# A change to a kernel

A Trainium2 kernel in Tile. Each change is traced through the code before it is run; then its result is given, and at the end why.

## The inputs

From the reference program:

~~~python
D_MODEL = 1024
BATCH = 1
SEQ = 256
DEPTH = 2
GRID_W = 64
N_GROUPS = 4
GROUP_W = D_MODEL // N_GROUPS
NA_HEADS = 4
NA_HEAD_DIM = GROUP_W // NA_HEADS
WIN_H = 8
WIN_W = 16
RWKV_HEADS = 4
RWKV_HEAD_DIM = GROUP_W // RWKV_HEADS
DECAY_LORA = 32
AAA_LORA = 32
GATE_LORA = 64
LN_X_EPS = 64e-5
POOL_GROUPS = 4
POOL_CH = GROUP_W // POOL_GROUPS
POOL_WINDOWS = (2, 4, 8, 16)
CONV_K = 3
FFN_DIM = 7 * D_MODEL // 2
N_EXPERTS = 8
TOP_K = 2
EXPERT_FFN = 7 * D_MODEL // 2
MOE_BLOCK = 256
N_DENSE = (DEPTH + 1) // 2
N_MOE = DEPTH // 2
RMS_EPS = 1e-6
RW_SHIFT_W = 3 * GROUP_W + DECAY_LORA + AAA_LORA
IN_W = 3 * GROUP_W + RW_SHIFT_W + GATE_LORA + GROUP_W + 3 * GROUP_W
kernel_name = 'hybrid_parallel_groups_encoder'
_drawn_inputs = setup_inputs
def setup_inputs(seed: int = 0) -> dict:
    key = jax.random.key(seed)
    keys = iter(jax.random.split(key, 32))
    def nrm(shape, std):
        return std * jax.random.normal(next(keys), shape, jnp.float32)
    def unif(shape, lo, hi):
        return jax.random.uniform(next(keys), shape, jnp.float32, lo, hi)
    G, L = GROUP_W, DEPTH
    return {
        'x': nrm((BATCH, SEQ, D_MODEL), 1.0),
        'c': nrm((BATCH, D_MODEL), 1.0),
        'ada_w': nrm((L, D_MODEL, 6 * D_MODEL), 0.5 * D_MODEL ** -0.5),
        'ada_b': nrm((L, 6 * D_MODEL), 0.02),
        'norm_g': 1.0 + nrm((L, 4, D_MODEL), 0.05),
        'w_in': nrm((L, D_MODEL, IN_W), D_MODEL ** -0.5),
        'w_out': nrm((L, N_GROUPS * G, D_MODEL), (N_GROUPS * G) ** -0.5),
        'na_rpb': nrm((L, NA_HEADS, 2 * WIN_H - 1, 2 * WIN_W - 1), 0.05),
        'rw_mu': unif((L, 2, RW_SHIFT_W), 0.0, 1.0),
        'rw_w0': unif((L, 2, G), -6.0, -1.0),
        'rw_w2': nrm((L, 2, DECAY_LORA, G), 0.5 * DECAY_LORA ** -0.5),
        'rw_a0': nrm((L, 2, G), 0.1),
        'rw_a2': nrm((L, 2, AAA_LORA, G), 0.5 * AAA_LORA ** -0.5),
        'rw_k_k': 0.85 + nrm((L, G), 0.05),
        'rw_k_a': 1.0 + nrm((L, G), 0.05),
        'rw_r_k': nrm((L, RWKV_HEADS, RWKV_HEAD_DIM), 0.1),
        'rw_lnx_w': 1.0 + nrm((L, G), 0.05),
        'rw_lnx_b': nrm((L, G), 0.02),
        'rw_g2': nrm((L, GATE_LORA, G), GATE_LORA ** -0.5),
        'pool_w': nrm((L, POOL_GROUPS, POOL_CH, POOL_CH), POOL_CH ** -0.5),
        'pool_scale': 1.0 + nrm((L, G), 0.1),
        'conv_w': nrm((L, CONV_K, G), CONV_K ** -0.5),
        'ffn_w1': nrm((N_DENSE, D_MODEL, FFN_DIM), D_MODEL ** -0.5),
        'ffn_w3': nrm((N_DENSE, D_MODEL, FFN_DIM), D_MODEL ** -0.5),
        'ffn_w2': nrm((N_DENSE, FFN_DIM, D_MODEL), FFN_DIM ** -0.5),
        'router_w': nrm((N_MOE, D_MODEL, N_EXPERTS), D_MODEL ** -0.5),
        'moe_w1': nrm((N_MOE, N_EXPERTS, D_MODEL, EXPERT_FFN), D_MODEL ** -0.5),
        'moe_w3': nrm((N_MOE, N_EXPERTS, D_MODEL, EXPERT_FFN), D_MODEL ** -0.5),
        'moe_w2': nrm((N_MOE, N_EXPERTS, EXPERT_FFN, D_MODEL), EXPERT_FFN ** -0.5),
    }
def setup_inputs(seed=0):
    import zlib
    import numpy as np
    out = dict(_drawn_inputs(seed))
    spreads = {}
    factors = {'na_rpb': 5.584, 'rw_w2': 4.566, 'rw_a0': 2.911, 'rw_lnx_w': 3.311, 'rw_lnx_b': 8.0}
    for name, (base, spread) in spreads.items():
        noise = np.random.default_rng([zlib.crc32(name.encode()), seed]).standard_normal(out[name].shape)
        drawn = base * np.exp(spread * noise) if base else spread * noise
        out[name] = __import__('jax').numpy.asarray(drawn.astype(out[name].dtype))
    for name, factor in factors.items():
        out[name] = (out[name] * factor).astype(out[name].dtype)
    return out
~~~

## The kernel

This version passes the check below. Parts that the changes do not touch are left out, as marked.

~~~python
from contextlib import ExitStack
import numpy as np
import concourse.bass as bass
import concourse.tile as tile
from concourse import mybir
from concourse._compat import with_exitstack
F32 = mybir.dt.float32
F32R = mybir.dt.float32r
U8 = mybir.dt.uint8
I32 = mybir.dt.int32
U32 = mybir.dt.uint32
AF = mybir.ActivationFunctionType
OP = mybir.AluOpType
AX = mybir.AxisListType
PSUM = bass.MemoryType.PSUM
T = 256
D = 1024
KB = D // 128
RMS_EPS = 1e-6
LN_X_EPS = 64e-5
DECAY = -0.6065306597126334
NE = 8
FFN_IT = 14
EXP_IT = 7
WINDOWS = (2, 4, 8, 16)
SH_M, SC_M, GT_M, SH_F, SC_F, GT_F = range(6)
_PC = [("mu", 14), ("w0", 4), ("a0", 4), ("kk", 2), ("ka", 2), ("rk", 2), ("lnw", 2), ("lnb", 2),
       ("ps", 2), ("cw", 6), ("ng", 32), ("ab", 48)]
PCO = {}
_o = 0
for _n, _w in _PC:
    PCO[_n] = _o
    _o += _w
NPC = _o
_CST = [("ident", 128), ("i2", 64), ("bones", 128), ("bones64", 128), ("m1", 256), ("m3", 128),
        ("rst", 512), ("x2", 64), ("xt2", 128), ("pinv", 512), ("iota", 128), ("tris", 128),
        ("ones", 128)]
CSO = {}
_o = 0
for _n, _w in _CST:
    CSO[_n] = (_o, _w)
    _o += _w
NCST = _o
NLV = 5
def _constants():
    c = {}
    p = np.arange(128)
    s = p % 64
    h = p // 64
    t = np.arange(64)
    c["ident"] = np.eye(128)
    c["i2"] = (s[:, None] == t[None]) * 1.0
    bo = (h[:, None] == h[None]) * 1.0
    c["bones"] = bo
    c["bones64"] = bo / 64.0
    m1 = np.zeros((128, 2, 2, 64))
    m1[:, 0, 0] = s[:, None] < t
    m1[:, 0, 1] = s[:, None] <= t
    m1[:, 1, 0] = s[:, None] > t
    m1[:, 1, 1] = s[:, None] >= t
    c["m1"] = m1.reshape(128, -1)
    m3 = np.zeros((128, 2, 64))
    m3[:, 0] = t[None] < s[:, None]
    m3[:, 1] = t[None] > s[:, None]
    c["m3"] = m3.reshape(128, -1)
    tt = np.arange(T)
    r = np.zeros((128, 2, T))
    r[:, 0] = (tt % 64 != 0)
    r[:, 1] = (tt % 64 != 63)
    c["rst"] = r.reshape(128, -1)
    c["x2"] = (s[:, None] // 2 == t[None] // 2) * 1.0
    c["xt2"] = (p[:, None] // 2 == p[None] // 2) * 1.0
    pi = np.zeros((128, 2, T))
    for g, w in enumerate(WINDOWS):
        lo = np.clip(tt - w // 2, 0, T)
        hi = np.clip(tt - w // 2 + w, 0, T)
        pi[(g % 2) * 64:(g % 2) * 64 + 64, g // 2] = 1.0 / (hi - lo)
    c["pinv"] = pi.reshape(128, -1)
    c["iota"] = np.broadcast_to(p[None], (128, 128))
    c["tris"] = (p[:, None] < p[None]) * 1.0
    c["ones"] = np.ones((128, 128))
    cst = np.concatenate([np.asarray(c[n], np.float32) for n, _ in _CST], axis=1)
    lx = np.zeros((128, NLV, 2, 64))
    lt = np.zeros((128, NLV, 2, 2, 64))
    for l in range(NLV):
        b = 2 << l
        sb, tb = s[:, None] // b, t[None] // b
        up = (sb % 2 == 0) & (tb == sb + 1)
        dn = (sb % 2 == 1) & (tb == sb - 1)
        lx[:, l, 0] = up
        lx[:, l, 1] = dn
        for hh in range(2):
            same = (h == hh)[:, None]
            lt[:, l, 0, hh] = dn & same
            lt[:, l, 1, hh] = up & same
    msk = np.concatenate([lx.reshape(128, -1), lt.reshape(128, -1)], axis=1).astype(np.float32)
    return np.ascontiguousarray(cst), np.ascontiguousarray(msk)
@with_exitstack
def kernel_body(ctx, tc, x, cc, cst, msk, ada, pcol, lora, poolw, rpb, win, winl, wout,
                               ffn, router, moe, out, stop=None):
    nc = tc.nc
    pe, act, dve, pool = nc.tensor, nc.scalar, nc.vector, nc.gpsimd
    per = ctx.enter_context(tc.tile_pool(name="per", bufs=1))
    wp = ctx.enter_context(tc.tile_pool(name="wp", bufs=2))
    psum = ctx.enter_context(tc.tile_pool(name="psum", bufs=4, space=PSUM))
    def pa(name="pa"):
        return psum.tile([128, 512], F32, name=name, tag="A", bufs=4)
    def pb(name="pb"):
        return psum.tile([128, 512], F32, name=name, tag="B", bufs=4)
    cs = per.tile([128, NCST], F32, name="cs")
    mk = per.tile([128, NLV * 6 * 64], U8, name="mk")
    xr = per.tile([128, 2, D], F32, name="xr")
    ccol = per.tile([128, KB], F32, name="ccol")
    csil = per.tile([128, KB], F32, name="csil")
    pcs = [per.tile([128, NPC], F32, name=f"pcs{l}") for l in range(2)]
    mods = [per.tile([128, 6, KB], F32, name=f"mods{l}") for l in range(2)]
    gcol = [per.tile([128, 4, KB], F32, name=f"gcol{l}") for l in range(2)]
    epsc = per.tile([128, 3], F32, name="epsc")
    gtB = per.tile([128, D], F32, name="gtB")
    rt = per.tile([128, KB, NE], F32, name="rt")
    nc.sync.dma_start(ccol, cc)
    nc.sync.dma_start(xr, x)
    act.dma_start(cs, cst)
    act.dma_start(pcs[0], pcol[0])
    pool.dma_start(pcs[1], pcol[1])
    pool.dma_start(rt, router)
    dve.memset(epsc[:, 0:1], RMS_EPS)
    dve.memset(epsc[:, 1:2], LN_X_EPS)
    def C(n):
        o, w = CSO[n]
        return cs[:, o:o + w]
    ident = C("ident")
    ones = C("ones")
    def P(l, n, i=0, w=1):
        return pcs[l][:, PCO[n] + i:PCO[n] + i + w]
    act.activation(csil, ccol, AF.Silu)
    def mm(o, a, b, start=True, stop=True):
        pe.matmul(o, a, b, start=start, stop=stop)
    def mm3(o, ah, al, bh, bl, start, stop):
        pe.matmul(o, ah, bh, start=start, stop=False)
        pe.matmul(o, ah, bl, start=False, stop=False)
        pe.matmul(o, al, bh, start=False, stop=stop)
    def raw_chunk(src, w=2048):
        raw = wp.tile([128, 2048], F32, name="raw", tag="raw", bufs=3)
        nc.sync.dma_start(raw[:, :w], src)
        return raw
    def chunk(src, w=2048):
        raw = raw_chunk(src, w)
        hi = wp.tile([128, 2048], F32R, name="whi", tag="hi", bufs=2)
        lo = wp.tile([128, 2048], F32R, name="wlo", tag="lo", bufs=2)
        act.activation(hi[:, :w], raw[:, :w], AF.Copy)
        dve.tensor_sub(lo[:, :w], raw[:, :w], hi[:, :w].bitcast(F32))
        return hi, lo
    def split(hi, lo, src):
        act.activation(hi, src, AF.Copy)
        dve.tensor_sub(lo, src, hi.bitcast(F32))
    def bcast_col(dst, col):
        for hf in range(2):
            p = pb("bc")
            for j in range(4):
                mm(p[:, j * 128:(j + 1) * 128],
                   col[:, 4 * hf + j:4 * hf + j + 1].to_broadcast([128, 128]), ident)
            act.activation(dst[:, hf * 512:(hf + 1) * 512], p, AF.Copy)
    def ada_vec(l, v):
        acc = per.tile([128, D], F32, name="acc", tag="acc", bufs=1)
        for ch in range(4):
            raw = raw_chunk(ada[l, v, ch])
            for j in range(2):
                k = 2 * ch + j
                s = raw[:, j * D:(j + 1) * D]
                if k == 0:
                    dve.tensor_scalar(acc, s, csil[:, 0:1], None, op0=OP.mult)
# ... lines 173 to 185 left out
    def rsqrt_small(dst, src, scale, eps):
        act.activation(dst, src, AF.Ln, scale=scale, bias=eps)
        act.activation(dst, dst, AF.Exp, scale=-0.5)
    def rstd_of(parts):
        n = len(parts[0])
        ss = per.tile([128, 2, 2], F32, name="ss", tag="ss", bufs=2)
        rs = per.tile([128, 2], F32, name="rs", tag="rs", bufs=2)
        for tb in range(2):
            for i, ap in enumerate(parts[tb]):
                j = per.tile([128, D], F32, name="junk", tag="junk", bufs=1)
                act.activation(j[:, :ap.shape[-1]], ap, AF.Square, accum_out=ss[:, tb, i:i + 1])
        if n == 2:
            dve.tensor_add(rs, ss[:, :, 0], ss[:, :, 1])
            rsqrt_small(rs, rs, 1.0 / D, epsc[:, 0:1])
        else:
            rsqrt_small(rs, ss[:, :, 0], 1.0 / D, epsc[:, 0:1])
        return rs
    def new_h():
        hh = per.tile([128, KB * T], F32R, name="hhi", tag="hhi", bufs=1)
        hl = per.tile([128, KB * T], F32R, name="hlo", tag="hlo", bufs=1)
        return hh, hl
    def h_transposed(l, w, v_sh):
        hh, hl = new_h()
        hh = hh.rearrange("p (k t) -> p k t", k=KB)
        hl = hl.rearrange("p (k t) -> p k t", k=KB)
        rs = rstd_of([[xr[:, 0, :]], [xr[:, 1, :]]])
        dg = per.tile([128, 2, 128], F32, name="dg", tag="dg", bufs=1)
        for tb in range(2):
            dve.tensor_scalar(dg[:, tb, :], ident, rs[:, tb:tb + 1], None, op0=OP.mult)
        for k2 in range(KB // 2):
            p = pb("ht").rearrange("p (j t) -> p j t", j=2)
            for j in range(2):
                k = 2 * k2 + j
                for tb in range(2):
                    mm(p[:, j, tb * 128:(tb + 1) * 128], xr[:, tb, k * 128:(k + 1) * 128], dg[:, tb, :])
            hf = per.tile([128, 2, T], F32, name="hf", tag="hf", bufs=2)
            for j in range(2):
                k = 2 * k2 + j
                act.activation(hf[:, j, :], p[:, j, :], AF.Identity, scale=gcol[l][:, w, k:k + 1],
                               bias=mods[l][:, v_sh, k:k + 1])
            dve.tensor_copy(hh[:, 2 * k2:2 * k2 + 2, :], hf)
            dve.tensor_sub(hl[:, 2 * k2:2 * k2 + 2, :], hf, hh[:, 2 * k2:2 * k2 + 2, :].bitcast(F32))
        return hh, hl
    def residual(ys):
        rs = rstd_of(ys)
        for tb in range(2):
            n = len(ys[tb])
            w = D // n
            for i in range(n):
                sl = slice(i * w, (i + 1) * w)
                t = per.tile([128, D], F32, name="junk", tag="junk", bufs=1)
                dve.scalar_tensor_tensor(t[:, :w], ys[tb][i], rs[:, tb:tb + 1], gtB[:, sl],
                                         op0=OP.mult, op1=OP.mult)
                dve.tensor_add(xr[:, tb, sl], xr[:, tb, sl], t[:, :w])
    def mixer(l, fillers):
        with ExitStack() as st:
            mp = st.enter_context(tc.tile_pool(name=f"mix{l}", bufs=1))
            def s2(name, w=512):
                return mp.tile([128, 576], F32, name=name, tag="s2", bufs=10)[:, 0:w]
            def s4(name):
                return mp.tile([128, 1024], F32, name=name, tag="s4", bufs=11)
            lr = mp.tile([128, 5, T], F32, name="lr")
            pw = mp.tile([128, 2, 128], F32, name="pw")
            zr = mp.tile([128, 7, T + 2], F32, name="zr")
            act.dma_start(lr, lora[l])
            act.dma_start(pw, poolw[l])
            omu = mp.tile([128, 14], F32, name="omu")
            hw0 = mp.tile([128, 4], F32, name="hw0")
            ha0 = mp.tile([128, 4], F32, name="ha0")
            oka = mp.tile([128, 2], F32, name="oka")
            pool.memset(zr[:, :, 0:1], 0.0)
            pool.memset(zr[:, :, T + 1:T + 2], 0.0)
            dve.tensor_scalar(omu, P(l, "mu", 0, 14), -1.0, 1.0, op0=OP.mult, op1=OP.add)
            dve.tensor_scalar(hw0, P(l, "w0", 0, 4), 0.5, None, op0=OP.mult)
            dve.tensor_scalar(ha0, P(l, "a0", 0, 4), 0.5, None, op0=OP.mult)
            dve.tensor_scalar(oka, P(l, "ka", 0, 2), -1.0, 1.0, op0=OP.mult, op1=OP.add)
            hh, hl = h_transposed(l, 0, SH_M)
            def z_pair(ci, nb=2):
                if nb == 1:
                    hi, lo = chunk(winl[l], 1024)
                else:
                    hi, lo = chunk(win[l, ci])
                hi = hi.rearrange("p (b k f) -> p b k f", b=2, k=KB)
                lo = lo.rearrange("p (b k f) -> p b k f", b=2, k=KB)
# ... lines 270 to 280 left out
            def shifted(b, e):
                return zr[:, b, 0:T] if e == 0 else zr[:, b, 2:T + 2]
            def cur(b):
                return zr[:, b, 1:T + 1]
            yhi = mp.tile([128, 2, T], F32R, name="yhi", tag="yhi", bufs=2)
            ylo = mp.tile([128, 2, T], F32R, name="ylo", tag="ylo", bufs=2)
            lin = mp.tile([128, 2, T], F32, name="lin")
# ... lines 288 to 295 left out
            def rw_prep(hp):
# ... lines 297 to 305 left out
                    zd[n] = z
                pw_ = pb("lw").rearrange("p (e t) -> p e t", e=2)
                pa_ = pb("la").rearrange("p (e t) -> p e t", e=2)
                ld = s2("ld").rearrange("p (e t) -> p e t", e=2)
                av = s2("av").rearrange("p (e t) -> p e t", e=2)
                for e in range(2):
                    mm(pw_[:, e, :], lr[:, e, ch], lin[:, e, :])
                    mm(pa_[:, e, :], lr[:, 2 + e, ch], lin[:, e, :])
                    i = 2 * e + hp
                    act.activation(ld[:, e, :], pw_[:, e, :], AF.Tanh, scale=0.5, bias=hw0[:, i:i + 1])
                    act.activation(av[:, e, :], pa_[:, e, :], AF.Tanh, scale=0.5, bias=ha0[:, i:i + 1])
                dve.tensor_scalar(ld, ld, 0.5 * DECAY, 0.5 * DECAY, op0=OP.mult, op1=OP.add)
                dve.tensor_scalar(av, av, 0.5, 0.5, op0=OP.mult, op1=OP.add)
                lc = s2("lc").rearrange("p (e t) -> p e t", e=2)
                rst = C("rst").rearrange("p (e t) -> p e t", e=2)
                dve.tensor_tensor_scan(lc[:, 0, :], rst[:, 0, :], ld[:, 0, :], 0.0, op0=OP.mult, op1=OP.add)
                dve.tensor_tensor_scan(lc[:, 1, ::-1], rst[:, 1, ::-1], ld[:, 1, ::-1], 0.0,
                                       op0=OP.mult, op1=OP.add)
                sq = s2("sq").rearrange("p (e t) -> p e t", e=2)
                act.activation(sq, zd["k"], AF.Square, scale=P(l, "kk", hp))
                pss = pb("ss")
                mm(pss, C("bones"), sq.rearrange("p e t -> p (e t)"))
                iv = s2("iv")
                dve.tensor_scalar(iv, pss, 1e-12, None, op0=OP.max)
                act.activation(iv, iv, AF.Ln)
                act.activation(iv, iv, AF.Exp, scale=-0.5)
                iv = iv.rearrange("p (e t) -> p e t", e=2)
                kn = s2("kn").rearrange("p (e t) -> p e t", e=2)
                dve.scalar_tensor_tensor(kn, zd["k"], P(l, "kk", hp), iv, op0=OP.mult, op1=OP.mult)
# ... lines 335 to 340 left out
                eP = mp.tile([128, 2, T], F32, name=f"eP{hp}")
# ... lines 342 to 345 left out
                def c4(ap):
                    return ap.rearrange("p e (c t) -> p e c t", c=4)
# ... lines 348 to 355 left out
                def bd_of(src, name):
                    b = s4(name).rearrange("p (n h t) -> p n h t", n=8, h=2)
                    pool.memset(b[0:64, :, 1, :], 0.0)
                    pool.memset(b[64:128, :, 0, :], 0.0)
                    for h in range(2):
                        q = slice(h * 64, (h + 1) * 64)
                        act.activation(b[q, :, h, :], src[q], AF.Copy)
                    return b
                def n8(ap):
                    return ap.rearrange("p e (c t) -> p (e c) t", c=4)
# ... lines 366 to 370 left out
            def flat(b, n):
                return b[:, n].rearrange("p h t -> p (h t)")
            def bd_new(name):
                b = s4(name).rearrange("p (n h t) -> p n h t", n=8, h=2)
                pool.memset(b[0:64, :, 1, :], 0.0)
                pool.memset(b[64:128, :, 0, :], 0.0)
                return b
            def put_bd(b, src, eng, sl=slice(0, 8)):
                for h in range(2):
                    q = slice(h * 64, (h + 1) * 64)
                    if eng is act:
                        act.activation(b[q, sl, h, :], src[q], AF.Copy)
                    else:
                        eng.tensor_copy(b[q, sl, h, :], src[q])
            def rw_core(hp):
                R = st_r[hp]
# ... lines 387 to 390 left out
                M = {}
# ... lines 392 to 410 left out
                def stacked(st_, name):
                    p = pb("sk").rearrange("p (n f) -> p n f", n=8)
                    for n in range(8):
                        mm(p[:, n, :], flat(st_, n), C("i2"))
                    b = bd_new(name)
                    put_bd(b, p, act)
                    return b, p
                sA, _ = stacked(bdA, "sA")
                sB, _ = stacked(bdB, "sB")
                sK, _ = stacked(bdK, "sK")
                sV, p = stacked(bdV, "sV")
# ... lines 422 to 425 left out
                X = s2("X").rearrange("p (n f) -> p n f", n=8)
                dve.tensor_mul(X, M["b"][:, :, :, 0, :].rearrange("p e c t -> p (e c) t"),
                               C("x2")[:, None, :].to_broadcast([128, 8, 64]))
                dve.tensor_add(X, X, C("i2")[:, None, :].to_broadcast([128, 8, 64]))
                XT = s4("XT").rearrange("p (n f) -> p n f", n=8)
                nTf = nT.rearrange("p n h t -> p n (h t)")
                dve.tensor_mul(XT, nTf, C("xt2")[:, None, :].to_broadcast([128, 8, 128]))
                dve.tensor_add(XT, XT, ident[:, None, :].to_broadcast([128, 8, 128]))
                mx = mk[:, 0:NLV * 128].rearrange("p (l e t) -> p l e t", l=NLV, e=2)
                mt = mk[:, NLV * 128:].rearrange("p (l e t) -> p l e t", l=NLV, e=2)
                for lv in range(NLV):
# ... lines 437 to 441 left out
                    act.activation(P1, p1, AF.Copy)
                    if not last:
                        P1b = bd_new("P1b")
                        put_bd(P1b, P1, act)
# ... lines 446 to 448 left out
                    for e in range(2):
                        dve.copy_predicated(X[:, 4 * e:4 * e + 4, :],
                                            mx[:, lv, e, None, :].to_broadcast([128, 4, 64]),
                                            p2[:, 4 * e:4 * e + 4, :])
                    if not last:
                        for e in range(2):
                            p3 = pb("p3").rearrange("p (c f) -> p c f", c=4)
# ... lines 456 to 473 left out
                S = {}
                for i in range(4):
                    for e in range(2):
# ... lines 477 to 482 left out
                        U = mp.tile([128, 64], F32, name="U", tag="U", bufs=2)
# ... lines 484 to 487 left out
                        if i < 3:
                            mm(pu[:, 64:128], flat(sK, n), vc[:, n, :], True, False)
                            if i:
                                mm(pu[:, 64:128], ident, S[e], False, False)
                            mm(pu[:, 64:128], flat(sB, n), U, False, True)
                            S1 = mp.tile([128, 64], F32, name="S", tag="S", bufs=4)
                            tc_ = c * 64 + (63 if e == 0 else 0)
# ... lines 495 to 536 left out
            def out_proj(ci, yh, yl, first, last):
                hi, lo = chunk(wout[l, ci])
                hi = hi.rearrange("p (b f) -> p b f", b=2)
                lo = lo.rearrange("p (b f) -> p b f", b=2)
                for b in range(2):
                    for tb in range(2):
                        ts = slice(tb * 128, (tb + 1) * 128)
                        for hf in range(2):
                            fs = slice(hf * 512, (hf + 1) * 512)
                            mm3(ya[tb][hf], yh[:, b, ts], yl[:, b, ts], hi[:, b, fs], lo[:, b, fs],
                                first and b == 0, last and b == 1)
            def attention():
                qz = s4("qz").rearrange("p (a h t) -> p a h t", a=2, h=2)
                pool.memset(qz[0:64, :, 1, :], 0.0)
                pool.memset(qz[64:128, :, 0, :], 0.0)
                p = z_pair(3)
                for h in range(2):
# ... lines 554 to 557 left out
                dve.tensor_copy(kt, p)
                hi, lo = chunk(win[l, 5])
                hi = hi.rearrange("p (k f) -> p k f", k=KB)
                lo = lo.rearrange("p (k f) -> p k f", k=KB)
# ... lines 562 to 570 left out
                for hp in range(2):
                    bi = s4("bi").rearrange("p (q h t) -> p q h t", q=2, h=2)
                    act.dma_start(bi, rpb[l, hp])
                    pt = [s2("pt").rearrange("p (k t) -> p k t", k=2) for _ in range(2)]
                    for qb in range(2):
# ... lines 576 to 581 left out
                        sm = mp.tile([128, 4], F32, name="sm", tag="sm", bufs=4)
                        dve.tensor_reduce(sm[:, 0:2], s, axis=AX.X, op=OP.max, negate=True)
                        for h in range(2):
                            act.activation(s[:, h, :], s[:, h, :], AF.Exp, bias=sm[:, h:h + 1],
# ... lines 586 to 599 left out
                    for h in range(2):
                        q = slice(h * 64, (h + 1) * 64)
                        dve.tensor_copy(yt[q, hp, :], p[q, h, :])
                split(yhi, ylo, yt)
            def pooling(yh, yl):
                PD = 16
                u = s2("pu", 576).rearrange("p (b t) -> p b t", b=2)
                pool.memset(u[:, :, 0:PD], 0.0)
                pool.memset(u[:, :, T + PD:], 0.0)
                p = z_pair(6)
                act.activation(u[:, :, PD:PD + T], p, AF.Copy)
                sa = s2("psa", 576).rearrange("p (b t) -> p b t", b=2)
                sb = s2("psb", 576).rearrange("p (b t) -> p b t", b=2)
                d = s2("pd").rearrange("p (b t) -> p b t", b=2)
                pin = C("pinv").rearrange("p (b t) -> p b t", b=2)
                src, n = u, T + 2 * PD
                for g, w in enumerate(WINDOWS):
                    dst = sa if g % 2 == 0 else sb
                    b0 = 0 if g < 2 else 1
                    n -= w // 2
                    dve.tensor_add(dst[:, b0:, 0:n], src[:, b0:, 0:n], src[:, b0:, w // 2:w // 2 + n])
                    q = slice((g % 2) * 64, (g % 2) * 64 + 64)
                    o = PD - w // 2
                    dve.tensor_mul(d[q, g // 2, :], dst[q, g // 2, o:o + T], pin[q, g // 2, :])
                    src = dst
                dve.tensor_sub(d, d, u[:, :, PD:PD + T])
                p = pb("pp").rearrange("p (b t) -> p b t", b=2)
                y = s2("py").rearrange("p (b t) -> p b t", b=2)
                for b in range(2):
# ... lines 629 to 631 left out
            def conv(yh, yl):
                b_ = s2("cb").rearrange("p (b t) -> p b t", b=2)
                c_ = s2("cc").rearrange("p (b t) -> p b t", b=2)
                pr = s2("cpr", 2 * T + 4).rearrange("p (b t) -> p b t", b=2)
                pool.memset(pr[:, :, 0:1], 0.0)
                pool.memset(pr[:, :, T + 1:], 0.0)
                p = z_pair(7)
                act.activation(b_, p, AF.Copy)
# ... lines 640 to 651 left out
            def ytile():
                return (mp.tile([128, 2, T], F32R, name="yhi", tag="yhi", bufs=2),
                        mp.tile([128, 2, T], F32R, name="ylo", tag="ylo", bufs=2))
# ... lines 655 to 665 left out
            conv(yh, yl)
            out_proj(2, yh, yl, False, False)
            while fillers:
                fillers.pop(0)()
            yhi_r, ylo_r = ytile()
            rw_core(0)
            rw_prep(1)
            rw_core(1)
            bcast_col(gtB, gcol[l][:, 1, :])
            out_proj(3, yhi_r, ylo_r, False, True)
            residual(ya)
    def ffn_layer(l, fillers):
        with ExitStack() as st:
            fp = st.enter_context(tc.tile_pool(name="ffn", bufs=2))
            hh, hl = h_transposed(l, 2, SH_F)
            ya = [[pa(f"yf{tb}{hf}") for hf in range(2)] for tb in range(2)]
            nf = len(fillers)
            def up(it):
                g = []
                for w in range(2):
                    hi, lo = chunk(ffn[it, w])
                    hi = hi.rearrange("p (b k f) -> p b k f", b=2, k=KB)
                    lo = lo.rearrange("p (b k f) -> p b k f", b=2, k=KB)
                    p = pb(f"g{w}").rearrange("p (b t) -> p b t", b=2)
                    for b in range(2):
                        for k in range(KB):
                            mm3(p[:, b, :], hi[:, b, k, :], lo[:, b, k, :], hh[:, k, :], hl[:, k, :],
                                k == 0, k == KB - 1)
                    g.append(p)
                sg = fp.tile([128, 2, T], F32, name="sg")
                act.activation(sg, g[0], AF.Silu)
                dve.tensor_mul(sg, sg, g[1])
                ah = fp.tile([128, 2, T], F32R, name="ah")
                al = fp.tile([128, 2, T], F32R, name="al")
                split(ah, al, sg)
                return ah, al
            def down(it, ah, al):
                hi, lo = chunk(ffn[it, 2])
                hi = hi.rearrange("p (b f) -> p b f", b=2)
                lo = lo.rearrange("p (b f) -> p b f", b=2)
                for b in range(2):
                    for tb in range(2):
                        ts = slice(tb * 128, (tb + 1) * 128)
                        for hf in range(2):
                            fs = slice(hf * 512, (hf + 1) * 512)
                            mm3(ya[tb][hf], ah[:, b, ts], al[:, b, ts], hi[:, b, fs], lo[:, b, fs],
                                it == 0 and b == 0, it == FFN_IT - 1 and b == 1)
            prev = None
            done = 0
            for it in range(FFN_IT):
                a = up(it)
                if prev is not None:
                    down(it - 1, *prev)
                prev = a
                while done < nf and done * FFN_IT < (it + 1) * nf:
                    fillers[done]()
                    done += 1
            down(FFN_IT - 1, *prev)
            bcast_col(gtB, gcol[l][:, 3, :])
            residual(ya)
    def moe_layer(l):
        with ExitStack() as st:
            ep = st.enter_context(tc.tile_pool(name="moe", bufs=2))
            one = st.enter_context(tc.tile_pool(name="moe1", bufs=1))
            gB = one.tile([128, D], F32, name="gB")
            sB = one.tile([128, D], F32, name="sB")
            bcast_col(gB, gcol[l][:, 2, :])
            bcast_col(sB, mods[l][:, SH_F, :])
            bcast_col(gtB, gcol[l][:, 3, :])
            hh, hl = new_h()
            hh = hh.rearrange("p (b d) -> p b d", b=2)
            hl = hl.rearrange("p (b d) -> p b d", b=2)
            rs = rstd_of([[xr[:, 0, :]], [xr[:, 1, :]]])
            hn = one.tile([128, 2, D], F32, name="hn")
            lg = one.tile([128, 2, NE], F32, name="lg")
            for tb in range(2):
                dve.scalar_tensor_tensor(hn[:, tb, :], xr[:, tb, :], rs[:, tb:tb + 1], gB,
                                         op0=OP.mult, op1=OP.mult)
                dve.tensor_add(hn[:, tb, :], hn[:, tb, :], sB)
                pl = pa("pl")
                hT = ep.tile([128, KB, 128], F32, name="hT", tag="sgw", bufs=2)
                for k4 in range(2):
                    p = pb("hT").rearrange("p (k t) -> p k t", k=4)
                    for j in range(4):
                        k = 4 * k4 + j
                        pe.transpose(p[:, j, :], hn[:, tb, k * 128:(k + 1) * 128], ident)
                    act.activation(hT[:, 4 * k4:4 * k4 + 4, :], p, AF.Copy)
                for k in range(KB):
                    mm(pl[:, 0:NE], hT[:, k, :], rt[:, k, :], k == 0, k == KB - 1)
                dve.tensor_copy(lg[:, tb, :], pl[:, 0:NE])
                split(hh[:, tb, :], hl[:, tb, :], hn[:, tb, :])
            m8 = one.tile([128, 2, 8], F32, name="m8")
            i8 = one.tile([128, 2, 8], U32, name="i8")
            f8 = one.tile([128, 2, 8], F32, name="f8")
            sel = one.tile([128, 2, NE], F32, name="sel")
            s2_ = one.tile([128, 2, NE], F32, name="s2_")
            gate = one.tile([128, 2, NE], F32, name="gate")
            gw = one.tile([128, 2, 4], F32, name="gw")
            posm = one.tile([128, 2, NE], F32, name="posm")
            it8 = C("iota")[:, 0:NE]
            for tb in range(2):
                dve.max(m8[:, tb, :], lg[:, tb, :])
                dve.max_index(i8[:, tb, :], m8[:, tb, :], lg[:, tb, :])
            dve.tensor_copy(f8, i8)
            dve.tensor_sub(gw[:, :, 0], m8[:, :, 1], m8[:, :, 0])
            act.activation(gw[:, :, 1], gw[:, :, 0], AF.Exp)
# ... lines 772 to 781 left out
            pp = pa("pos")
            mm(pp[:, 0:8], C("tris"), sel[:, 0, :])
            mm(pp[:, 8:16], C("tris"), sel[:, 1, :], True, False)
            mm(pp[:, 8:16], ones, sel[:, 0, :], False, True)
            mm(pp[:, 16:24], ones, sel[:, 0, :], True, False)
# ... lines 787 to 790 left out
            cnt = one.tile([128, 8], F32, name="cnt")
            dve.tensor_copy(cnt, pp[:, 16:24])
            yac = one.tile([128, 2, D], F32, name="yac")
            gsl = one.tile([128, NE + 3], F32, name="gsl")
            def gather(cols, w):
                xe = ep.tile([128, KB, 2, 256], F32R, name="xe", tag="xe", bufs=2)
                for k in range(KB):
                    ks = slice(k * 128, (k + 1) * 128)
                    p = pa("gx").rearrange("p (m s) -> p m s", m=2)
                    for m, s in ((0, hh), (1, hl)):
                        for tb in range(2):
                            mm(p[:, m, 0:w], s[:, tb, ks], cols[:, tb, 0:w], tb == 0, tb == 1)
                    act.activation(xe[:, k, :, 0:w], p[:, :, 0:w], AF.Copy)
                return xe
            def onehot(dst, ps):
                for tb in range(2):
                    dve.tensor_scalar(dst[:, tb, :], C("iota"), ps[:, tb:tb + 1], None, op0=OP.is_equal)
            def slot_gate(oh, g, i):
                p = pa("sg")
                for tb in range(2):
                    mm(p[:, 0:1], oh[:, tb, :].bitcast(F32), g[:, tb:tb + 1], tb == 0, tb == 1)
                dve.tensor_copy(gsl[:, i:i + 1], p[:, 0:1])
            def up(src, xe, eo, it):
# ... lines 814 to 826 left out
                sg = ep.tile([128, 512], F32, name="sg")
# ... lines 828 to 830 left out
            def mid(sg):
                p = pa("aT")
                for j in range(4):
                    pe.transpose(p[:, j * 128:(j + 1) * 128], sg[:, j * 128:(j + 1) * 128], ident)
                ah = ep.tile([128, 4, 128], F32R, name="ah")
                al = ep.tile([128, 4, 128], F32R, name="al")
                p = p.rearrange("p (j s) -> p j s", j=4)
                act.activation(ah, p, AF.Copy)
                dve.tensor_sub(al, p, ah.bitcast(F32))
                return ah, al
            def down(src, ye, ah, al, it):
                for hf in range(2):
                    hi, lo = chunk(src(it, 4 + hf))
                    hi = hi.rearrange("p (j f) -> p j f", j=2)
                    lo = lo.rearrange("p (j f) -> p j f", j=2)
                    for j in range(2):
                        jj = 2 * hf + j
                        for c in range(2):
                            cs_ = slice(c * 512, (c + 1) * 512)
                            mm3(ye[c], ah[:, jj, :], al[:, jj, :], hi[:, j, cs_], lo[:, j, cs_],
                                it == 0 and jj == 0, it == EXP_IT - 1 and jj == 3)
            def combine(ye, gi, oh, first):
                po = pa("ohT")
                for tb in range(2):
                    pe.transpose(po[:, tb * 128:(tb + 1) * 128], oh[:, tb, :].bitcast(F32), ident)
                oT = ep.tile([128, 2, 128], F32R, name="oT", bufs=1)
                act.activation(oT, po[:, 0:256].rearrange("p (b s) -> p b s", b=2), AF.Copy)
                yh = ep.tile([128, 2, 512], F32R, name="yh", bufs=1)
                yl = ep.tile([128, 2, 512], F32R, name="yl", bufs=1)
# ... lines 860 to 873 left out
            def fixed(e):
                return lambda it, i: moe[(e * EXP_IT + it) * 6 + i]
            ohs = {}
            xes = {}
            def prepare(pr):
                oh = ep.tile([128, 2, 2, 128], F32R, name="oh", tag="oh", bufs=2)
                for j in range(2):
                    e = 2 * pr + j
                    onehot(oh[:, :, j, :], posm[:, :, e])
                    slot_gate(oh[:, :, j, :], gate[:, :, e], e)
                    ohs[e] = oh[:, :, j, :]
                xe = gather(oh.rearrange("p b j s -> p b (j s)"), 256)
                xes[2 * pr], xes[2 * pr + 1] = (xe, 0), (xe, 1)
# ... lines 887 to 889 left out
            for e in range(NE):
                for it in range(EXP_IT):
                    sg = up(fixed(e), *xes[e], it)
                    if pend is not None:
                        pe_, pit, psg = pend
                        if pit == 0:
# ... lines 896 to 900 left out
                    pend = (e, it, sg)
                    if it == 4 and e % 2 == 1 and e + 1 < NE:
                        prepare((e + 1) // 2)
            pe_, pit, psg = pend
# ... lines 905 to 907 left out
            oc = one.tile([1, 8], F32, name="oc")
            oi = one.tile([1, 8], U32, name="oi")
            of = one.tile([1, 8], I32, name="of")
            ox = one.tile([1, 8], I32, name="ox")
            oif = one.tile([1, 8], F32, name="oif")
# ... lines 913 to 917 left out
            cb8 = one.tile([128, 8], F32, name="cb8")
            ci8 = one.tile([128, 8], U32, name="ci8")
            cf8 = one.tile([128, 8], F32, name="cf8")
# ... lines 921 to 923 left out
            def over(i):
                ov = nc.values_load(of[0:1, i:i + 1], min_val=0, max_val=1)
                with tc.If(ov > 0):
                    base = nc.sync.value_load(ox[0:1, i:i + 1], min_val=0, max_val=(NE - 1) * EXP_IT * 6)
                    def src(it, j):
                        return moe[bass.ds(base + (it * 6 + j), 1)].rearrange("o p f -> p (o f)")
                    es = one.tile([128, NE], F32, name="es", tag="es")
                    dve.tensor_scalar(es, it8, cf8[:, i:i + 1], None, op0=OP.is_equal)
                    pe2 = one.tile([128, 2, 2], F32, name="pe2", tag="pe2")
                    tmp = one.tile([128, NE], F32, name="etmp", tag="etmp")
# ... lines 934 to 938 left out
                    oh = ep.tile([128, 2, 128], F32R, name="oho", tag="oh", bufs=2)
# ... lines 940 to 950 left out
            residual([[yac[:, 0, :]], [yac[:, 1, :]]])
    mraw = raw_chunk(msk, NLV * 6 * 64)
    act.activation(mk, mraw[:, :NLV * 6 * 64], AF.Copy)
    ada_vec(0, SC_M)
    ada_vec(0, SH_M)
    mixer(0, [lambda v=v: ada_vec(0, v) for v in (GT_M, SC_F, SH_F)])
    if stop == 1:
        nc.sync.dma_start(out, xr)
        return
    ffn_layer(0, [lambda v=v: v() for v in
                  [lambda: ada_vec(0, GT_F)] +
                  [lambda v=v: ada_vec(1, v) for v in (SC_M, SH_M, GT_M)]])
    if stop == 2:
        nc.sync.dma_start(out, xr)
        return
    mixer(1, [lambda v=v: ada_vec(1, v) for v in (SC_F, SH_F, GT_F)])
    if stop == 3:
        nc.sync.dma_start(out, xr)
        return
    moe_layer(1)
    nc.sync.dma_start(out, xr)
def _pack(inp):
    g = {k: np.asarray(v) for k, v in inp.items()}
    L = 2
    f = np.float32
    o = {}
    o["x"] = g["x"].reshape(2, 128, D).transpose(1, 0, 2)
    o["cc"] = g["c"].reshape(KB, 128).T
    o["cst"], o["msk"] = _constants()
    o["ada"] = g["ada_w"].reshape(L, 4, 2, 128, 6, D).transpose(0, 4, 1, 3, 2, 5).reshape(L, 6, 4, 128, 2048)
    def colw(a, n):
        return a.reshape(a.shape[:-1] + (n, 128))
    pc = np.zeros((L, 128, NPC), f)
    def put(l, n, a):
        a = np.moveaxis(a, -1, 0).reshape(128, -1)
        pc[l, :, PCO[n]:PCO[n] + a.shape[1]] = a
    for l in range(L):
        mu = np.zeros((2, 896), f)
        mu[:, :832] = g["rw_mu"][l]
        put(l, "mu", colw(mu, 7))
        put(l, "w0", colw(g["rw_w0"][l], 2))
        put(l, "a0", colw(g["rw_a0"][l], 2))
        put(l, "kk", colw(g["rw_k_k"][l], 2))
# ... lines 994 to 1000 left out
        put(l, "ab", colw(g["ada_b"][l].reshape(6, D), 8))
    o["pcol"] = pc
    lo = np.zeros((L, 128, 5, 256), f)
    for e in range(2):
        lo[:, 0:32, e] = g["rw_w2"][:, e]
        lo[:, 32:64, 2 + e] = g["rw_a2"][:, e]
    lo[:, 64:128, 4] = g["rw_g2"]
    o["lora"] = lo
    pw = np.zeros((L, 128, 2, 128), f)
    for q in range(4):
        s = slice((q % 2) * 64, (q % 2) * 64 + 64)
        pw[:, s, q // 2, s] = g["pool_w"][:, q]
    o["poolw"] = pw
    col = np.arange(64)
    start = np.clip(col - 8, 0, 48)
# ... lines 1016 to 1021 left out
    b = b.transpose(0, 1, 2, 4, 3, 5).reshape(L, 2, 2, 2, 128, T)
    o["rpb"] = b.transpose(0, 1, 4, 3, 2, 5).reshape(L, 2, 128, 1024)
    w = g["w_in"]
    blk = lambda c: w[:, :, c:c + 128].reshape(L, KB, 128, 128).transpose(0, 2, 1, 3)
    R0, P0, C0 = 768, 1664, 1920
    pairs = [(R0, R0 + 128), (R0 + 256, R0 + 384), (R0 + 512, R0 + 640), (0, 128), (256, 384), None,
             (P0, P0 + 128), (C0, C0 + 128), (C0 + 256, C0 + 384), (C0 + 512, C0 + 640)]
    wi = np.zeros((L, 10, 128, 2048), f)
    for i, pr in enumerate(pairs):
        if pr is None:
            wi[:, i] = w[:, :, 512:768].reshape(L, KB, 128, 256).transpose(0, 2, 1, 3).reshape(L, 128, 2048)
        else:
            wi[:, i] = np.stack([blk(pr[0]), blk(pr[1])], axis=2).reshape(L, 128, 2048)
    o["win"] = wi
    o["winl"] = blk(R0 + 768).reshape(L, 128, 1024)
    wo = g["w_out"].reshape(L, 4, 2, 128, D).transpose(0, 1, 3, 2, 4).reshape(L, 4, 128, 2048)
    o["wout"] = wo[:, [0, 2, 3, 1]]
    ff = np.zeros((FFN_IT, 3, 128, 2048), f)
    for i, n in enumerate(("ffn_w1", "ffn_w3")):
        a = g[n][0].reshape(KB, 128, FFN_IT, 2, 128)
        ff[:, i] = a.transpose(2, 1, 3, 0, 4).reshape(FFN_IT, 128, 2048)
    ff[:, 2] = g["ffn_w2"][0].reshape(FFN_IT, 2, 128, D).transpose(0, 2, 1, 3).reshape(FFN_IT, 128, 2048)
    o["ffn"] = ff
    o["router"] = g["router_w"][0].reshape(KB, 128, NE).transpose(1, 0, 2)
    mo = np.zeros((NE, EXP_IT, 6, 128, 2048), f)
    for i, n in enumerate(("moe_w1", "moe_w3")):
        a = g[n][0].reshape(NE, 2, 4, 128, EXP_IT, 512)
        mo[:, :, 2 * i:2 * i + 2] = a.transpose(0, 4, 1, 3, 2, 5).reshape(NE, EXP_IT, 2, 128, 2048)
    a = g["moe_w2"][0].reshape(NE, EXP_IT, 2, 2, 128, D)
    mo[:, :, 4:6] = a.transpose(0, 1, 2, 4, 3, 5).reshape(NE, EXP_IT, 2, 128, 2048)
    o["moe"] = mo.reshape(NE * EXP_IT * 6, 128, 2048)
    return {k: np.ascontiguousarray(v) for k, v in o.items()}
_INS = ["x", "cc", "cst", "msk", "ada", "pcol", "lora", "poolw", "rpb", "win", "winl", "wout", "ffn",
        "router", "moe"]
def kernel(**inputs):
    import concourse.bacc as _bacc
    import concourse.tile as _tile
    from concourse.bass_utils import run_bass_kernel_spmd as _run
    packed = _pack(inputs)
    nc = _bacc.Bacc("TRN2", target_bir_lowering=False, num_devices=1)
    arrays, args = {}, []
    for name in _INS:
        a = packed[name]
        arrays[f"in_{name}_dram"] = a
        args.append(nc.dram_tensor(f"in_{name}_dram", a.shape, mybir.dt.from_np(a.dtype),
                                   kind="ExternalInput").ap())
    args.append(nc.dram_tensor("out_0_dram", (128, 2, D), F32, kind="ExternalOutput").ap())
    with _tile.TileContext(nc) as tc:
        kernel_body(tc, *args)
    r = _run(nc, [arrays], core_ids=[0])
    y = np.asarray(r.results[0]["out_0_dram"])
    return np.ascontiguousarray(y.reshape(128, 2, D).transpose(1, 0, 2)).reshape(1, T, D)
~~~

## The check

Each version is built for the chip and then run in the instruction-level simulator with its race detector on. The run must end, and the outputs must be finite and agree with the reference within bounds. A version can fail by a data race, a semaphore race, a deadlock, NaN or inf, wrong values, a read of memory that it has not written, or a refusal by the build. The simulator fills memory that was never written with NaN and refuses most reads of bytes that still belong to an earlier tile. Tile gives a tile its slot at its first write; tiles of one tag take their slots in the order in which the code first writes them, while other ready work may be reordered; a deadlock over slots is found when the kernel is built.

## Change 1, to the kernel above

~~~diff
--- before.py
+++ after.py
@@ -33,7 +33,7 @@
     _o += _w
 NPC = _o
 _CST = [("ident", 128), ("i2", 64), ("bones", 128), ("bones64", 128), ("m1", 256), ("m3", 128),
-        ("rst", 512), ("x2", 64), ("xt2", 128), ("pinv", 512), ("iota", 128), ("tris", 128),
+        ("x2", 64), ("xt2", 128), ("iota", 128), ("tris", 128),
         ("ones", 128)]
 CSO = {}
 _o = 0
@@ -80,6 +80,7 @@
     c["tris"] = (p[:, None] < p[None]) * 1.0
     c["ones"] = np.ones((128, 128))
     cst = np.concatenate([np.asarray(c[n], np.float32) for n, _ in _CST], axis=1)
+    cs2 = np.concatenate([c["rst"], c["pinv"]], axis=1).astype(np.float32)
     lx = np.zeros((128, NLV, 2, 64))
     lt = np.zeros((128, NLV, 2, 2, 64))
     for l in range(NLV):
@@ -94,9 +95,9 @@
             lt[:, l, 0, hh] = dn & same
             lt[:, l, 1, hh] = up & same
     msk = np.concatenate([lx.reshape(128, -1), lt.reshape(128, -1)], axis=1).astype(np.float32)
-    return np.ascontiguousarray(cst), np.ascontiguousarray(msk)
+    return cst, cs2, msk
 @with_exitstack
-def kernel_body(ctx, tc, x, cc, cst, msk, ada, pcol, lora, poolw, rpb, win, winl, wout,
+def kernel_body(ctx, tc, x, cc, cst, cst2, msk, ada, pcol, lora, poolw, rpb, win, winl, wout,
                                ffn, router, moe, out, stop=None):
     nc = tc.nc
     pe, act, dve, pool = nc.tensor, nc.scalar, nc.vector, nc.gpsimd
@@ -140,17 +141,28 @@
         pe.matmul(o, ah, bh, start=start, stop=False)
         pe.matmul(o, ah, bl, start=False, stop=False)
         pe.matmul(o, al, bh, start=False, stop=stop)
+    NR, NH = 3, 2
+    xw = {"pool": None, "r": 0, "h": 0, "nr": 0, "nh": 0}
+    def slot(kind, base, extra, tag, dt, name):
+        xw[kind] += 1
+        if xw["pool"] is not None and xw[kind] % (base + extra) >= base:
+            return xw["pool"].tile([128, 2048], dt, name=name, tag="x" + tag, bufs=extra)
+        return wp.tile([128, 2048], dt, name=name, tag=tag, bufs=base)
     def raw_chunk(src, w=2048):
-        raw = wp.tile([128, 2048], F32, name="raw", tag="raw", bufs=3)
+        raw = slot("r", NR, xw["nr"], "raw", F32, "raw")
         nc.sync.dma_start(raw[:, :w], src)
         return raw
     def chunk(src, w=2048):
         raw = raw_chunk(src, w)
-        hi = wp.tile([128, 2048], F32R, name="whi", tag="hi", bufs=2)
-        lo = wp.tile([128, 2048], F32R, name="wlo", tag="lo", bufs=2)
+        hi = slot("h", NH, xw["nh"], "hi", F32R, "whi")
+        xw["h"] -= 1
+        lo = slot("h", NH, xw["nh"], "lo", F32R, "wlo")
         act.activation(hi[:, :w], raw[:, :w], AF.Copy)
         dve.tensor_sub(lo[:, :w], raw[:, :w], hi[:, :w].bitcast(F32))
         return hi, lo
+    def extra(st, nr, nh):
+        xw.update(pool=st.enter_context(tc.tile_pool(name="xw", bufs=1)), r=0, h=0, nr=nr, nh=nh)
+        st.callback(lambda: xw.update(pool=None))
     def split(hi, lo, src):
         act.activation(hi, src, AF.Copy)
         dve.tensor_sub(lo, src, hi.bitcast(F32))
@@ -249,6 +261,8 @@
             zr = mp.tile([128, 7, T + 2], F32, name="zr")
             act.dma_start(lr, lora[l])
             act.dma_start(pw, poolw[l])
+            c2 = mp.tile([128, 2, 512], F32, name="c2")
+            act.dma_start(c2, cst2.rearrange("p (a b) -> p a b", a=2))
             omu = mp.tile([128, 14], F32, name="omu")
             hw0 = mp.tile([128, 4], F32, name="hw0")
             ha0 = mp.tile([128, 4], F32, name="ha0")
@@ -317,7 +331,7 @@
                 dve.tensor_scalar(ld, ld, 0.5 * DECAY, 0.5 * DECAY, op0=OP.mult, op1=OP.add)
                 dve.tensor_scalar(av, av, 0.5, 0.5, op0=OP.mult, op1=OP.add)
                 lc = s2("lc").rearrange("p (e t) -> p e t", e=2)
-                rst = C("rst").rearrange("p (e t) -> p e t", e=2)
+                rst = c2[:, 0, :].rearrange("p (e t) -> p e t", e=2)
                 dve.tensor_tensor_scan(lc[:, 0, :], rst[:, 0, :], ld[:, 0, :], 0.0, op0=OP.mult, op1=OP.add)
                 dve.tensor_tensor_scan(lc[:, 1, ::-1], rst[:, 1, ::-1], ld[:, 1, ::-1], 0.0,
                                        op0=OP.mult, op1=OP.add)
@@ -611,7 +625,7 @@
                 sa = s2("psa", 576).rearrange("p (b t) -> p b t", b=2)
                 sb = s2("psb", 576).rearrange("p (b t) -> p b t", b=2)
                 d = s2("pd").rearrange("p (b t) -> p b t", b=2)
-                pin = C("pinv").rearrange("p (b t) -> p b t", b=2)
+                pin = c2[:, 1, :].rearrange("p (b t) -> p b t", b=2)
                 src, n = u, T + 2 * PD
                 for g, w in enumerate(WINDOWS):
                     dst = sa if g % 2 == 0 else sb
@@ -677,6 +691,7 @@
     def ffn_layer(l, fillers):
         with ExitStack() as st:
             fp = st.enter_context(tc.tile_pool(name="ffn", bufs=2))
+            extra(st, 4, 2)
             hh, hl = h_transposed(l, 2, SH_F)
             ya = [[pa(f"yf{tb}{hf}") for hf in range(2)] for tb in range(2)]
             nf = len(fillers)
@@ -727,8 +742,10 @@
         with ExitStack() as st:
             ep = st.enter_context(tc.tile_pool(name="moe", bufs=2))
             one = st.enter_context(tc.tile_pool(name="moe1", bufs=1))
-            gB = one.tile([128, D], F32, name="gB")
-            sB = one.tile([128, D], F32, name="sB")
+            pro = ExitStack()
+            pr_ = pro.enter_context(tc.tile_pool(name="moep", bufs=1))
+            gB = pr_.tile([128, D], F32, name="gB")
+            sB = pr_.tile([128, D], F32, name="sB")
             bcast_col(gB, gcol[l][:, 2, :])
             bcast_col(sB, mods[l][:, SH_F, :])
             bcast_col(gtB, gcol[l][:, 3, :])
@@ -736,14 +753,14 @@
             hh = hh.rearrange("p (b d) -> p b d", b=2)
             hl = hl.rearrange("p (b d) -> p b d", b=2)
             rs = rstd_of([[xr[:, 0, :]], [xr[:, 1, :]]])
-            hn = one.tile([128, 2, D], F32, name="hn")
+            hn = pr_.tile([128, 2, D], F32, name="hn")
             lg = one.tile([128, 2, NE], F32, name="lg")
             for tb in range(2):
                 dve.scalar_tensor_tensor(hn[:, tb, :], xr[:, tb, :], rs[:, tb:tb + 1], gB,
                                          op0=OP.mult, op1=OP.mult)
                 dve.tensor_add(hn[:, tb, :], hn[:, tb, :], sB)
                 pl = pa("pl")
-                hT = ep.tile([128, KB, 128], F32, name="hT", tag="sgw", bufs=2)
+                hT = pr_.tile([128, KB, 128], F32, name="hT", bufs=2)
                 for k4 in range(2):
                     p = pb("hT").rearrange("p (k t) -> p k t", k=4)
                     for j in range(4):
@@ -754,6 +771,8 @@
                     mm(pl[:, 0:NE], hT[:, k, :], rt[:, k, :], k == 0, k == KB - 1)
                 dve.tensor_copy(lg[:, tb, :], pl[:, 0:NE])
                 split(hh[:, tb, :], hl[:, tb, :], hn[:, tb, :])
+            pro.close()
+            extra(st, 2, 1)
             m8 = one.tile([128, 2, 8], F32, name="m8")
             i8 = one.tile([128, 2, 8], U32, name="i8")
             f8 = one.tile([128, 2, 8], F32, name="f8")
@@ -976,7 +995,7 @@
     o = {}
     o["x"] = g["x"].reshape(2, 128, D).transpose(1, 0, 2)
     o["cc"] = g["c"].reshape(KB, 128).T
-    o["cst"], o["msk"] = _constants()
+    o["cst"], o["cst2"], o["msk"] = _constants()
     o["ada"] = g["ada_w"].reshape(L, 4, 2, 128, 6, D).transpose(0, 4, 1, 3, 2, 5).reshape(L, 6, 4, 128, 2048)
     def colw(a, n):
         return a.reshape(a.shape[:-1] + (n, 128))
@@ -1051,7 +1070,7 @@
     mo[:, :, 4:6] = a.transpose(0, 1, 2, 4, 3, 5).reshape(NE, EXP_IT, 2, 128, 2048)
     o["moe"] = mo.reshape(NE * EXP_IT * 6, 128, 2048)
     return {k: np.ascontiguousarray(v) for k, v in o.items()}
-_INS = ["x", "cc", "cst", "msk", "ada", "pcol", "lora", "poolw", "rpb", "win", "winl", "wout", "ffn",
+_INS = ["x", "cc", "cst", "cst2", "msk", "ada", "pcol", "lora", "poolw", "rpb", "win", "winl", "wout", "ffn",
         "router", "moe"]
 def kernel(**inputs):
     import concourse.bacc as _bacc
~~~

### Trace

1. Hunks in order.
 - `_CST` loses `rst` and `pinv`; `CSO`, `NCST` and tile `cs` shrink.
 - `_constants` builds `cs2` and returns three arrays.
 - `kernel_body` gains parameter `cst2`.
 - `slot` and `extra` are added, with state `xw`. `raw_chunk` and `chunk` draw from `wp` tags raw/hi/lo or from pool `xw` tags xraw/xhi/xlo.
 - `mixer` gains tile `c2` and a load on the ACT queue; `rst` and `pin` become views of it.
 - `ffn_layer` calls `extra(st, 4, 2)`.
 - `moe_layer` moves gB, sB, hn and hT into pool `moep`, closes it, then calls `extra(st, 2, 1)`.
 - `_pack` and `_INS` carry `cst2`.

2. Constants. Old NCST = 128+64+128+128+256+128+512+64+128+512+128+128+128 = 2432. New NCST = 1408. `CSO` is rebuilt from the same list that the concatenation walks, so offsets and data agree: `x2` now starts at 128+64+128+128+256+128 = 832 in both. `c["rst"]` and `c["pinv"]` are still computed, each [128, 512]. `cs2` is [128, 1024] in float32. Does any printed `C("rst")` or `C("pinv")` remain? The two printed ones are both replaced. Parts of `rw_prep` and `pooling` are left out, and nothing printed shows another use.

3. Argument order. `_INS` gives x, cc, cst, cst2, msk, and the signature reads `x, cc, cst, cst2, msk`. `_constants` returns cst, cs2, msk and is unpacked in that order. The final dict comprehension still makes every array contiguous and it covers `cst2`, so removing the inner `ascontiguousarray` has no effect on the data.

4. `c2`. The DRAM side is rearranged as "p (a b) -> p a b" with a=2, giving [128, 2, 512], the shape of the tile. Row a=0 holds columns 0..511 = rst, and row a=1 holds pinv. `c2[:, 0, :]` splits to [128, 2, 256], as before. The writer is `act.dma_start(c2, ...)`, placed before `rw_prep` and `pooling`, and Tile records the dependency. In `pooling`, `pin[q, g // 2, :]` and `dst[q, ...]` start on the same partition, 0 or 64, so the two SBUF inputs of the multiply share a quadrant. In the scan both start at partition 0. In the second mixer the pool is new and the load is issued again, so the bytes belong to that tile.

5. Can the load of `c2` block ACT for ever? It stands after the loads of `lr` and `pw` on the same queue, into a tag with one slot and one writer. It needs earlier users of that space to finish, and those precede it in program order. No later ACT instruction is awaited.

6. `slot` by hand, pool None: `xw["pool"] is not None` is false, so tag raw with 3 slots and tags hi/lo with 2 each are used, exactly as before. The counters grow harmlessly.

7. `slot` in the FFN, r = h = 0 at the start, nr = 4, nh = 2. Raw counts 1 and 2 modulo 7 are below 3, so they use `wp`; 3, 4, 5 and 6 use xraw (4 slots); 7 gives 0 and uses `wp`. For hi/lo, the first chunk takes h to 1, back to 0, and to 1 again, so both halves see 1 and use `wp`. The second sees 2 and uses x, the third sees 3 and uses x, and the fourth sees 4 modulo 4 = 0 and uses `wp`. One counter step per chunk, with hi and lo on the same side. Tag names "x" + tag keep raw, hi and lo apart, and each tag has a fixed shape, dtype and bufs.

8. Does a tile die while in use? For FFN `up(it)` the chunks are consumed by matmuls issued straight after, and `down` follows likewise. No code holds a chunk across the next wrap. In `ada_vec` each raw is used within its own loop trip on the printed lines; the rest is left out. Slots of each tag are reused only after their readers, and the readers precede the next write in program order. No cycle of slots arises.

9. MoE: nr = 2 and nh = 1, so raw goes modulo 5 and h modulo 3. Raw 3 and 4 use xraw (2 slots), and h = 2, 5, 8 use xhi and xlo (1 slot each). A chunk in the single xhi slot is read by its matmuls, two more chunks pass through `wp`, then it is rewritten. Last fixed trip: e = 7, it = 6, same pattern. Inside `tc.If` the counters move at trace time only; if the branch is skipped, its tiles are not read outside it.

10. Pool order. FFN enters `ffn`, then `xw`, then the callback. On exit the callback sets the pool to None, then `xw` closes, then `ffn`. MoE enters `moe`, `moe1`, `moep`; `pro.close()` removes the last opened, then `xw` opens. Nesting is last in, first out throughout. No `chunk` call lies in the printed prologue before `extra`.

11. Are gB, sB, hn or hT read after `pro.close()`? The last printed reads are the `scalar_tensor_tensor` with gB, the add of sB, the `split` from hn and the logits matmul from hT, all inside the closed loop. Does `xw` reuse bytes before those reads end? It takes tracked tiles in a later pool, the same handover as from mixer to FFN, so Tile orders the first xraw DMA after the readers. hT moves with bufs=2 and one allocation site.

12. Space, bytes per partition. `per`: cs 5632, mk 1920, xr 8192, ccol and csil 64, pcs 960, mods 384, gcol 256, epsc 32, gtB 4096, rt 256, acc 4096, ss and rs 128, junk 4096, hhi and hlo 16384, dg 1024, hf 4096, together 51616. `wp`: 7 × 8192 = 57344. Sum 108960.
 - Mixer: cs −4096 and c2 +4096 give zero change against a version that built.
 - FFN: 12288 + 8 × 8192 = 65536 more, giving 186784, comfortable.
 - MoE: ep has xe 32768, sg 4096, ah/al 8192, oh 4096, oT 1024, yh/yl 8192 = 58368. `moe1` has yac 8192 and small tiles 992 = 9184. `xw` is 4 × 8192 = 32768. Total 209280.

13. Is 209280 within the limit? The Trainium skill's SBUF page gives about 208 KiB usable, 212992, so 3712 bytes remain. The prologue phase has 24576 in `moep` instead of 32768, so it is smaller. The change over the old MoE is −4096 −16384 −8192 +32768 = +4096. Parts of `ada_vec`, `combine`, `over` and the expert `up` are left out and might hold tiles; one above 3712 bytes in total would overflow. Printed mixer tiles alone reach 101728 + 108960 = 210688 and that built, so the MoE figure lies under a proven total. This stays the one open risk.

14. Values. No arithmetic changes; only the location of weights, constants and the prologue tiles gB, sB, hn and hT. PSUM tags and matmul flags are untouched.

15. Forecast. No race, stale read or wrong value follows from the printed lines. The riskiest new access is the first DMA into `xraw` over the former `moep` bytes; it is closed by `pro.close()` standing after `split(hh[:, tb, :], hl[:, tb, :], hn[:, tb, :])` and by Tile's tracking of releases. The remaining doubt is MoE space, with 3712 bytes to spare before the left-out tiles. A pass is expected.

Verdict before the run: it passes the check (chance of passing: 85 in 100).

### Result

The version passed the check.

## Why change 1 passed

A near version was refused by the build:

~~~text
ValueError: Not enough space for pool "xw" with 32 kb per partition, max_allocated=0 in MemoryType.SB. There was 31.46875 kb per partition left
  Pool allocated at kernel.py:163
  line 1086, in kernel: kernel_body(tc, *args)
~~~

From that version to this one (the hunks that bear on the fault; 4 others are left out):

~~~diff
--- before.py
+++ after.py
@@ -34,5 +34,5 @@
 NPC = _o
 _CST = [("ident", 128), ("i2", 64), ("bones", 128), ("bones64", 128), ("m1", 256), ("m3", 128),
-        ("rst", 512), ("x2", 64), ("xt2", 128), ("pinv", 512), ("iota", 128), ("tris", 128),
+        ("x2", 64), ("xt2", 128), ("iota", 128), ("tris", 128),
         ("ones", 128)]
 CSO = {}
@@ -261,4 +262,6 @@
             act.dma_start(lr, lora[l])
             act.dma_start(pw, poolw[l])
+            c2 = mp.tile([128, 2, 512], F32, name="c2")
+            act.dma_start(c2, cst2.rearrange("p (a b) -> p a b", a=2))
             omu = mp.tile([128, 14], F32, name="omu")
             hw0 = mp.tile([128, 4], F32, name="hw0")
@@ -329,5 +332,5 @@
                 dve.tensor_scalar(av, av, 0.5, 0.5, op0=OP.mult, op1=OP.add)
                 lc = s2("lc").rearrange("p (e t) -> p e t", e=2)
-                rst = C("rst").rearrange("p (e t) -> p e t", e=2)
+                rst = c2[:, 0, :].rearrange("p (e t) -> p e t", e=2)
                 dve.tensor_tensor_scan(lc[:, 0, :], rst[:, 0, :], ld[:, 0, :], 0.0, op0=OP.mult, op1=OP.add)
                 dve.tensor_tensor_scan(lc[:, 1, ::-1], rst[:, 1, ::-1], ld[:, 1, ::-1], 0.0,
@@ -623,5 +626,5 @@
                 sb = s2("psb", 576).rearrange("p (b t) -> p b t", b=2)
                 d = s2("pd").rearrange("p (b t) -> p b t", b=2)
-                pin = C("pinv").rearrange("p (b t) -> p b t", b=2)
+                pin = c2[:, 1, :].rearrange("p (b t) -> p b t", b=2)
                 src, n = u, T + 2 * PD
                 for g, w in enumerate(WINDOWS):
~~~

The place that the change relieves is SBUF space in `moe_layer`, where `extra(st, 2, 1)` opens pool `xw`: two raw, one hi and one lo slot of 8192 bytes make 32768, the "32 kb" of the message. The FFN call would ask for 65536, so the refusal is very likely the MoE one.

The near version had 31.46875 KiB left, 544 bytes short. It already carried the pool `moep` and `pro.close()`, but kept `rst` and `pinv` in `_CST`. Those are 1024 float32 columns, 4096 bytes, in `cs`, a tile of pool `per` that lives through every phase.

Here `_CST` drops both and `c2 = mp.tile([128, 2, 512], F32, name="c2")` holds them in the mixer's pool, which is closed before MoE. The room rises to 35.46875 KiB, so `xw` fits with 3552 bytes over. In the mixer, `cs` loses 4096 bytes and `c2` adds 4096, so that phase does not grow.

The values stay right because `c2[:, 0, :]` is `rst` and `c2[:, 1, :]` is `pinv`, in the order in which `cs2` joins them, and each mixer loads its own copy. The rule that a pool must fit in what is left comes from the message.

On a chip. No chip run of this version is shown, and a pass in the simulator leaves that open.

The trace in hindsight. The forecast was right. Steps 12 and 13 decided it: 209280 bytes counted against 212992, 3712 spare. The message implies 3552 spare, so 160 bytes more are taken by tiles in left-out lines or by other builder use; which one is not shown. The pass settles the open space doubt of step 13, and that the left-out parts of `rw_prep` and `pooling` hold no other use of the removed constants (step 2). Steps 8 and 13 rested partly on left-out lines of `ada_vec`, `combine` and `over`.

To carry over. When a change adds a phase-local pool near the SBUF limit, add up the fullest phase in bytes, including the tiles of the lasting pool that this phase never reads, and check that moving such a tile leaves the phase that receives it no larger.
